# A change to a kernel

A Trainium2 kernel in raw Bass. Each change is traced through the code before it is run; then its result is given, and at the end why.

## The inputs

From the reference program:

~~~python
D_MODEL = 2048
BATCH = 1
SEQ = 512
DEPTH = 1
PLE_DIM = 256
MLA_HEADS = 8
QK_NOPE = 128
QK_ROPE = 64
V_HEAD = 128
Q_LORA = 512
KV_LORA = 256
ROPE_THETA = 10000.0
Q_BLOCK = 128
SGU_GROUPS = 8
SGU_GROUP_DIM = 128
CHUNK = 128
MLA_WIDTH = MLA_HEADS * V_HEAD
SGU_WIDTH = SGU_GROUPS * SGU_GROUP_DIM
MIX_WIDTH = MLA_WIDTH + SGU_WIDTH
OFF_CKV = Q_LORA
OFF_KR = Q_LORA + KV_LORA
OFF_U = OFF_KR + QK_ROPE
OFF_V = OFF_U + SGU_WIDTH
IN_COLS = OFF_V + SGU_WIDTH
PEER_HEADS = 8
PEER_KEYS = 128
PEER_QDIM = 256
PEER_TOPK = 16
N_EXPERTS = PEER_KEYS * PEER_KEYS
EPS = 1e-6
kernel_name = "hymba_mla_sgu_peer_ple_block"
_drawn_inputs = setup_inputs
def setup_inputs(seed: int = 0) -> dict:
    key = jax.random.key(seed)
    ks = iter(jax.random.split(key, 40))
    def nrm(shape, scale):
        return jax.random.normal(next(ks), shape, dtype=jnp.float32) * scale
    def gain(shape):
        return 1.0 + nrm(shape, 0.02)
    L = DEPTH
    x = nrm((BATCH, SEQ, D_MODEL), 1.0)
    p = nrm((DEPTH, BATCH, SEQ, PLE_DIM), 1.0)
    positions = (jax.random.randint(next(ks), (BATCH, 1), 0, 4096, dtype=jnp.int32)
                 + jnp.arange(SEQ, dtype=jnp.int32)[None, :])
    return {
        "x": x,
        "p": p,
        "positions": positions,
        "g_mix": gain((L, D_MODEL)),
        "w_in": nrm((L, D_MODEL, IN_COLS), D_MODEL ** -0.5),
        "g_cq": gain((L, Q_LORA)),
        "w_uq": nrm((L, Q_LORA, MLA_HEADS * (QK_NOPE + QK_ROPE)), Q_LORA ** -0.5),
        "g_ckv": gain((L, KV_LORA)),
        "w_ukv": nrm((L, KV_LORA, MLA_HEADS * (QK_NOPE + V_HEAD)), KV_LORA ** -0.5),
        "g_ln_sgu": gain((L, SGU_GROUPS, SGU_GROUP_DIM)),
        "b_ln_sgu": nrm((L, SGU_GROUPS, SGU_GROUP_DIM), 0.02),
        "w_sgu": nrm((L, SGU_GROUPS, CHUNK, CHUNK), CHUNK ** -0.5),
        "b_sgu": gain((L, SGU_GROUPS, CHUNK)),
        "g_out_attn": gain((L, MLA_WIDTH)),
        "g_out_sgu": gain((L, SGU_WIDTH)),
        "w_out": nrm((L, MIX_WIDTH, D_MODEL), MIX_WIDTH ** -0.5),
        "g_ffn": gain((L, D_MODEL)),
        "w_peer_q": nrm((L, D_MODEL, PEER_HEADS * PEER_QDIM), D_MODEL ** -0.5),
        "peer_k1": nrm((L, PEER_HEADS, PEER_KEYS, PEER_QDIM // 2), (PEER_QDIM // 2) ** -0.5),
        "peer_k2": nrm((L, PEER_HEADS, PEER_KEYS, PEER_QDIM // 2), (PEER_QDIM // 2) ** -0.5),
        "peer_u": nrm((L, N_EXPERTS, D_MODEL), D_MODEL ** -0.5),
        "peer_v": nrm((L, N_EXPERTS, D_MODEL), PEER_HEADS ** -0.5),
        "g_ple": gain((L, D_MODEL)),
        "w_ple_gate": nrm((L, D_MODEL, D_MODEL), D_MODEL ** -0.5),
        "w_ple_proj": nrm((L, PLE_DIM, D_MODEL), PLE_DIM ** -0.5),
        "g_final": gain((D_MODEL,)),
    }
def setup_inputs(seed=0):
    import zlib
    import numpy as np
    out = dict(_drawn_inputs(seed))
    spreads = {}
    factors = {'g_cq': 3.633,
     'g_ckv': 2.765,
     'g_ln_sgu': 23.554,
     'b_ln_sgu': 25.01,
     'b_sgu': 16.718,
     'g_out_attn': 10.805,
     'g_out_sgu': 11.006,
     'g_ffn': 10.756,
     'g_ple': 64.0,
     'g_final': 7.494}
    for name, (base, spread) in spreads.items():
        noise = np.random.default_rng([zlib.crc32(name.encode()), seed]).standard_normal(out[name].shape)
        drawn = base * np.exp(spread * noise) if base else spread * noise
        out[name] = __import__('jax').numpy.asarray(drawn.astype(out[name].dtype))
    for name, factor in factors.items():
        out[name] = (out[name] * factor).astype(out[name].dtype)
    return out
~~~

## The kernel

This version passes the check below. Parts that the changes do not touch are left out, as marked.

~~~python
import math
import concourse.bass as bass
from concourse import mybir
from contextlib import ExitStack, contextmanager
P = 128
T = 512
NT = T // P
D = 2048
KD = D // P
HEADS = 8
ROPE_D = 64
QL, KVL = 512, 256
KQ, KKV = QL // P, KVL // P
SGU_TILES = 8
TOPK = 16
KEYS = 128
EPS = 1e-6
BT = 16
# ... lines 19 to 24 left out
B_PICKS = TOPK // PARTS
# ... lines 26 to 44 left out
for _j in range(PICKS):
    _at = _j % 3 if _j < U_PICKS - LATE else 2 if _j < U_PICKS else 3 + _j % 2
    ROW_USED.append(max([j for j in range(_j) if ROW_AT[j] == _at], default=-1))
# ... lines 48 to 53 stand in the diff
def two_pi_parts():
    parts, left = [], 2 * PI
    for _ in range(3):
        scale = 2.0 ** (8 - math.frexp(left)[1])
        parts.append(math.floor(left * scale) / scale)
# ... lines 59 to 61 left out
STREAM = [("v", [1, 1, 1, 4] * 2), ("c", [1] * 7), ("u", [1] * 8), ("uq", [4] * 3), ("ukv", [8] * 2),
          ("out", [1] * 16), ("head", [1] * (2 + HEAD_U) * HEADS), ("pu", [1] * (KEYS - ROUTE_U)), ("pv", [2] * KEYS),
          ("proj", [8] * 2), ("gate", [1] * 14 + [2] * 2)]
S0 = {}
# ... lines 66 to 68 left out
    S0[_name] = _n
# ... lines 70 to 90 left out
        self.eng, self.sem, self.base, self.k = eng, sem, 0, 0
# ... lines 92 to 104 left out
def trunk_layer(nc, a, stream, out, gates_dram, pre_dram):
    F, R, U32, I32 = mybir.dt.float32, mybir.dt.float32r, mybir.dt.uint32, mybir.dt.int32
# ... lines 107 to 110 left out
    KB = 1024
    def at(name, shape, dt, offset):
        return nc.alloc_sbuf_tensor_at(name, [P] + shape, dt, offset=base + offset)
    H0, A0, RING0, W0, M0, C0 = 0, 32 * KB, 96 * KB, 144 * KB, 176 * KB, 192 * KB
    hT = at("hT", [KD, T], F, H0)
    vtok = at("vtok", [NT, 1024], F, H0)
    cT = at("cT", [7, T], F, H0 + 16 * KB)
    perm = at("perm", [P], F, H0 + 30 * KB)
    ln_stats = at("ln_stats", [8, 6], F, H0 + 30 * KB + 512)
# ... lines 120 to 125 stand in the diff
    kT = at("kT", [HEADS, T], F, A0 + 24 * KB)
    vA = at("vA", [NT, 1024], F, A0 + 40 * KB)
    ckvH = at("ckvH", [KKV, T], R, A0 + 56 * KB)
    ckvL = at("ckvL", [KKV, T], R, A0 + 60 * KB)
    raw = [at(f"raw{i}", [2048], F, RING0 + 8 * KB * i) for i in range(2)]
    raw += [at(f"raw{2 + i}", [2048], F, A0 + (32 + 8 * i) * KB) for i in range(2)]
    wH = [at(f"wH{i}", [2048], R, RING0 + (16 + 8 * i) * KB) for i in range(2)]
    wL = [at(f"wL{i}", [2048], R, RING0 + (32 + 8 * i) * KB) for i in range(2)]
    mixT = at("mixT", [KD, T], F, W0)
    cqH = at("cqH", [KQ, T], R, W0)
    cqL = at("cqL", [KQ, T], R, W0 + 8 * KB)
# ... lines 137 to 157 left out
    krT = at("krT", [T], F, M0 + 8 * KB)
    rstdB = at("rstdB", [T], F, M0 + 10 * KB)
# ... lines 160 to 177 left out
    tmp = [at(f"tmp{i}", [T], F, C0 + 2 * KB * i) for i in range(2)]
# ... lines 179 to 210 left out
    with ctx:
        ps = ctx.enter_context(nc.psum_tensor("ps", [P, 8, 512], F))
        def sem(name):
            return ctx.enter_context(nc.semaphore(name))
# ... lines 215 to 219 left out
        hi_ready, lo_ready, tile_done = sem("hi_ready"), sem("lo_ready"), sem("tile_done")
        dve_step, pool_step = sem("dve_step"), sem("pool_step")
        consts_ready, ones_ready, ws_masked = sem("consts_ready"), sem("ones_ready"), sem("ws_masked")
# ... lines 223 to 229 stand in the diff
        angle_ready, trig_ready = sem("angle_ready"), sem("trig_ready")
# ... lines 231 to 236 stand in the diff
        h_mixed, a_read = sem("h_mixed"), sem("a_read")
        tok_done, tok_ready, u_scaled, sgu_scaled = sem("tok_done"), sem("tok_ready"), sem("u_scaled"), sem("sgu_scaled")
# ... lines 239 to 242 left out
        keys_loaded = sem("keys_loaded")
# ... lines 244 to 261 left out
        row_summed, row_mean, row_root, row_diag, row_spread = (
            sem("row_summed"), sem("row_mean"), sem("row_root"), sem("row_diag"), sem("row_spread"))
        out_ready, out_stored = sem("out_ready"), sem("out_stored")
        block = ctx.enter_context(nc.Block())
# ... lines 266 to 271 stand in the diff
        _at = 0
        for name, k in (("mix", 16), ("cq", 4), ("ckv", 2), ("sgu", 8), ("attn", 8), ("ffn", 16), ("ple", 16), ("final", 16)):
            N_SQ[name] = _at
            _at += k
# ... lines 276 to 282 stand in the diff
        def _(sp):
            def load(n, src, parity):
                if isinstance(n, int):
                    sp.wait_ge(lo_ready, RAW_PREV[n] + 1)
                    parity = raw_at(n)
                else:
                    sp.wait_ge(lo_ready, n - 1)
                sp.dma_start(raw[parity][:, :], src).then_inc(raw_loaded[parity], 16)
            sp.dma_start(raw[0][:, 0:1024], stream["v"][0, :, 0:1024]).then_inc(first_loaded, 16)
            sp.dma_start(gains[:, :], a["gains"]).then_inc(gains_loaded, 16)
            for i in range(8):
                sp.dma_start(hT[:, 2 * i:2 * i + 2, :], a["x"][:, 2 * i:2 * i + 2, :]).then_inc(x_loaded[i], 16)
# ... lines 295 to 325 left out
            for c in range(KEYS - GROUP, KEYS):
                load(nu + c, stream["pu"][c, :, :], c % 2)
                if c == KEYS - GROUP:
                    for b in range(2):
                        sp.wait_ge(gates_added[b], 16 * NTD * TOPK * HEADS // 2)
                    sp.wait_ge(b_loaded, 32 * SETS)
                load_chunk(c - KEYS + GROUP, c % 2)
            def load_value(v):
                if v == 4:
                    sp.wait_ge(tile_done, CUM[S0["pv"] - 1])
# ... lines 336 to 354 left out
            for v in range(KEYS - GROUP + 2, KEYS):
                load_value(v)
                if v == KEYS - 3:
                    sp.wait_ge(tile_done, CUM[S0["pv"] + GROUP * (NGROUPS - 1) - 1])
# ... lines 359 to 364 left out
            for half in range(2):
                t = slice(256 * half, 256 * half + 256)
                for i in range(4):
                    sp.wait_ge(out_ready, 16 * half + 4 * i + 4)
                    sp.dma_start(out[:, 4 * i:4 * i + 4, t], hT[:, 4 * i:4 * i + 4, t]).then_inc(out_stored, 16)
            sp.wait_ge(out_stored, 16 * 8)
        @block.gpsimd
        def _(pool):
# ... lines 373 to 377 left out
            for dst, src in ((ident[:, :], a["consts"][:, 0:128]), (iota[:, :], a["consts"][:, 128:128 + TOPK])):
                pool.dma_start(dst, src).then_inc(consts_loaded, 16)
            pool.dma_start(tok_base[:, :], a["consts"][:, 386:390]).then_inc(consts_loaded, 16)
            pool.wait_ge(act_lo, 8)
# ... lines 382 to 387 left out
            pool.wait_ge(act_lo, KD)
# ... lines 389 to 395 left out
            for i in range(fills):
# ... lines 397 to 401 left out
                if i == 11:
                    pool.wait_ge(v_ready, 4)
                    pool.dma_start(krT[:, :].bitcast(I32), a["pos"].partition_broadcast(P)).then_inc(pos_loaded, 16)
            for b in range(2):
                pool.wait_ge(gates_zeroed[b], 16 * ((fills + 1 - b) // 2))
# ... lines 407 to 415 stand in the diff
            def add_gates(n):
                h, r = divmod(n, NTD * TOPK)
# ... lines 418 to 424 left out
                pool.indirect_dma_start(
                    out=gates_flat, out_offset=bass.IndirectOffsetOnAxis(ap=idx_d[0:m, t, c:c + 1], axis=0),
                    in_=gates_r[0:m, t, c:c + 1], in_offset=None, compute_op=ALU.add).then_inc(gates_added[h % 2], 16)
# ... lines 428 to 442 left out
            def apply_gates(c, b):
                pool.wait_ge(pre_loaded[b], (c - b) * 8 + 16)
                pool.wait_ge(gates_loaded[b], (c - b) * 8 + 16)
                nc.gpsimd.tensor_tensor(pre_in[b][:, :], pre_in[b][:, :], gate_in[b][:, :], ALU.mult).then_inc(act_gated, 1)
# ... lines 447 to 466 left out
        def _(act):
            A = nc.scalar.activation
            def hi(n, parity, used, late=0):
# ... lines 470 to 475 left out
                if not (isinstance(used, int) and used <= 0):
                    act.wait_ge(tile_done, used)
                A(wH[parity][:, :], raw[at_n][:, :], ACT.Copy).then_inc(hi_ready, 1)
            def square(name, k, src):
                n = N_SQ[name] + k
                if not (isinstance(n, int) and n < 2):
                    act.wait_ge(sq_added, n - 1)
                A(sq[k0(k) % 2][:, :], src, ACT.Square).then_inc(sq_ready, 1)
            def root(name):
                act.wait_ge(mean_ready, NORMS[name] + 1)
                dst = rstd_of(name)
                A(dst[:, :], dst[:, :], ACT.Sqrt).then_inc(root_ready, 1)
# ... lines 488 to 497 stand in the diff
                return k if isinstance(k, int) else 0
            act.wait_ge(first_loaded, 16)
            A(wH[0][:, 0:1024], raw[0][:, 0:1024], ACT.Copy).then_inc(first_hi, 1)
            act.wait_ge(gains_loaded, 16)
            def first_hi_of(k):
                act.wait_ge(x_loaded[k // 2], 16)
                gain_hi("mix", k)
# ... lines 505 to 507 left out
            A(wH[0][:, 1024:2048], raw[0][:, 1024:2048], ACT.Copy).then_inc(hi_ready, 1)
# ... lines 509 to 519 left out
            A(causalR[:, :], rstd[:, 0:P], ACT.Copy).then_inc(consts_ready, 1)
# ... lines 521 to 526 left out
            for cb in range(2):
# ... lines 528 to 533 left out
                for tt in range(NT):
                    act.wait_ge(tile_done, 7 * cb + 4 + tt)
                    A(vtok[:, tt, cb * 512:cb * 512 + 512], ps[:, tt, :], ACT.Gelu_apprx_tanh,
                      scale=rtok[:, tt:tt + 1]).then_inc(v_gelu, 1)
# ... lines 538 to 546 left out
            for m in range(8):
# ... lines 548 to 560 left out
                if m == 6:
                    act.wait_ge(c_scaled, KQ + KKV)
                    for k in range(KQ):
                        A(cqH[:, k, :], cT[:, k, :], ACT.Copy).then_inc(act_hi, 1)
# ... lines 565 to 570 left out
            for s in range(3):
                n = S0["uq"] + s
                hi(n + 1, (n + 1) % 2, CUM[n - 1])
                if s == 0:
                    for k in range(KKV):
                        A(ckvH[:, k, :], cT[:, KQ + k, :], ACT.Copy).then_inc(act_hi, 1)
                for m in range(4):
                    t = 4 * s + m
                    if t < SGU_TILES:
                        act.wait_ge(sgu_ready, t + 1)
                        square("sgu", t, mixT[:, 8 + t, :])
                    act.wait_ge(tile_done, CUM[n - 1] + m + 1)
                    A(qT[:, t, :], ps[:, 4 + t % 4, :], ACT.Copy).then_inc(uq_copied, 1)
            for s in range(2):
                n = S0["ukv"] + s
                hi(n + 1, (n + 1) % 2, CUM[n - 1])
                for m in range(8):
# ... lines 588 to 595 stand in the diff
                    hi(S0["out"] + 1, 1, CUM[S0["out"] - 1])
                if n < ITEMS:
                    w = P * (n % NT + 1)
# ... lines 599 to 601 left out
                    A(prob[n % 2][:, 0:w], ps[:, n % 3, 0:w], ACT.Exp, bias=nbias[:, n:n + 1], scale=SCALE,
                      accum_out=rsum[:, n:n + 1]).then_inc(exp_done, 1)
                m = n - 2
                if 0 <= m < ITEMS:
                    w = P * (m % NT + 1)
                    act.wait_ge(pt_done, m + 1)
                    if m >= 2:
# ... lines 609 to 630 stand in the diff
                A(sq[j][:, :], hT[:, 2 * i + j, :], ACT.Square).then_inc(sq_ready, 1)
            mixed_square(0, 0)
# ... lines 633 to 641 left out
            for k in range(KD - 1):
                act.wait_ge(a_read, k + 1)
# ... lines 644 to 658 left out
            def head(h, b, i, m, first=False):
# ... lines 660 to 666 left out
                act.wait_ge(tile_done, at_n(0))
                A(pqT[b][:, 0, :], ps[:, 0, :], ACT.Copy).then_inc(pq_copied, 1)
# ... lines 669 to 672 left out
                act.wait_ge(tile_done, at_n(1))
                A(pqT[b][:, 1, :], ps[:, 1, :], ACT.Copy).then_inc(pq_copied, 1)
# ... lines 675 to 685 left out
            for r in range(4):
                act.wait_ge(b_tok_done, r + 1)
                A(b_early[:, 4 * r:4 * r + 4, TA:T], ps[:, r, :].rearrange("p (a b) -> p a b", a=4), ACT.Copy).then_inc(b_tok_early, 1)
# ... lines 689 to 715 left out
            def bring_set(i):
                h, r = divmod(i, PARTS)
                dst = slice(i * BT, (i + 1) * BT)
                src = slice(h * TOPK + r * B_PICKS, h * TOPK + (r + 1) * B_PICKS)
# ... lines 720 to 784 left out
            def gate_tile(i, j):
# ... lines 786 to 792 left out
                A(sq[j][:, :], hT[:, 2 * i + j, :], ACT.Square).then_inc(sq_ready, 1)
# ... lines 794 to 800 left out
            for half in range(2):
                t = slice(256 * half, 256 * half + 256)
                for j in range(2):
                    n = 14 + 2 * half + j
                    act.wait_ge(g_scaled, n + 1)
                    A(tmp[j][:, t], tmp[j][:, t], ACT.Sigmoid).then_inc(sig_done, 1)
                    act.wait_ge(h_gated, n + 1)
                    act.wait_ge(sq_added, N_SQ["final"] - 1 + n)
                    A(sq[j][:, t], hT[:, 14 + j, t], ACT.Square).then_inc(sq_ready, 1)
                row_root_of(2 + half, slice(2 * half, 2 * half + 2))
        @block.vector
        def _(dve):
# ... lines 813 to 816 left out
            def lo(n, parity):
                dve.wait_ge(hi_ready, n + 1)
                src = raw[raw_at(n) if isinstance(n, int) else parity]
                V.tensor_tensor(wL[parity][:, :], src[:, :], wH[parity][:, :].bitcast(F), ALU.subtract).then_inc(lo_ready, 1)
            def add_square(name, k, first=False, par=None):
# ... lines 822 to 828 left out
                else:
                    dve.wait_ge(sq_added, n)
                    V.tensor_tensor(ssum[:, :], ssum[:, :], s[:, :], ALU.add).then_inc(sq_added, 1)
            def mean_of(name, width, bank):
                dst = rstd_of(name)
                dve.wait_ge(sum_done, NORMS[name] + 1)
                V.tensor_scalar(dst[:, :], ps[:, bank, :], 1.0 / width, EPS, ALU.mult, ALU.add).then_inc(mean_ready, 1)
            def row_mean_of(n, width, bank, t):
                dve.wait_ge(row_summed, n)
                V.tensor_scalar(rtok[:, t], ps[:, bank, t], 1.0 / width, EPS, ALU.mult, ALU.add).then_inc(row_mean, 1)
            def row_inverse(n, t, diag=diag):
# ... lines 840 to 843 left out
                V.tensor_tensor(diag[:, t, :], ident[:, :].unsqueeze(1).to_broadcast([P, count, P]),
                                rtok[:, t].unsqueeze(2).to_broadcast([P, count, P]), ALU.mult).then_inc(row_diag, 1)
            def inverse_root(name, width, bank):
                mean_of(name, width, bank)
                dst = rstd_of(name)
# ... lines 849 to 866 stand in the diff
                                       ALU.mult, ALU.subtract).then_inc(act_lo, 1)
            def token_rms(n, bank):
# ... lines 869 to 871 left out
            V.tensor_tensor(wL[0][:, 0:1024], raw[0][:, 0:1024], wH[0][:, 0:1024].bitcast(F), ALU.subtract).then_inc(first_lo, 1)
            gain_lo("mix", 0)
            gain_lo("mix", 1)
            dve.wait_ge(hi_ready, 1)
            V.tensor_tensor(wL[0][:, 1024:2048], raw[0][:, 1024:2048], wH[0][:, 1024:2048].bitcast(F),
                            ALU.subtract).then_inc(lo_ready, 1)
            gain_lo("mix", 2)
# ... lines 879 to 899 left out
            def layer_norm(t):
# ... lines 901 to 918 left out
                V.tensor_tensor(v, v, sgu_rows[:, 2, :, :].rearrange("p a b -> p (a b)"), ALU.add).then_inc(v_ready, 1)
# ... lines 920 to 928 left out
            def angle(dst, quarter):
# ... lines 930 to 935 left out
                src = tmp[0]
                for part in two_pi_parts():
                    st.did(V.scalar_tensor_tensor(dst[:, :], tmp[1][:, :], -part, src[:, :], ALU.mult, ALU.add))
                    st.settle()
                    src = dst
# ... lines 941 to 947 left out
            for m in range(8):
# ... lines 949 to 970 left out
                if m == 6:
                    for k in range(KQ):
                        dve.wait_ge(act_hi, N_SC["cq"] + k + 1)
                        V.tensor_tensor(cqL[:, k, :], cT[:, k, :], cqH[:, k, :].bitcast(F), ALU.subtract).then_inc(act_lo, 1)
                dve.wait_ge(tile_done, CUM[n])
                V.tensor_tensor(mixT[:, 8 + m, :], ps[:, 4 + m % 2, :], rstd[:, :], ALU.mult).then_inc(u_scaled, 1)
            for s in range(3):
                lo(S0["uq"] + s + 1, (S0["uq"] + s + 1) % 2)
                if s == 0:
                    for k in range(KKV):
                        dve.wait_ge(act_hi, N_SC["ckv"] + k + 1)
                        V.tensor_tensor(ckvL[:, k, :], cT[:, KQ + k, :], ckvH[:, k, :].bitcast(F), ALU.subtract).then_inc(act_lo, 1)
                if s == 2:
                    continue
                for g in range(4 * s, 4 * s + 4):
# ... lines 986 to 988 left out
                    else:
                        dve.wait_ge(sgu_ready, g - 1)
# ... lines 991 to 996 left out
                    V.tensor_tensor(mixT[:, 8 + g, :], mixT[:, 8 + g, :], tmp[g % 2][:, :], ALU.mult).then_inc(sgu_ready, 1)
# ... lines 998 to 1000 left out
            def rope(j, src, dst):
                st.did(V.tensor_tensor(tmp[0][:, :], src, cosT[:, :], ALU.mult))
                dve.wait_ge(swap_done, j + 1)
                st.did(V.tensor_tensor(tmp[1][:, :], ps[:, 2 + j % 2, :], sinT[:, :], ALU.mult))
                st.settle()
                V.tensor_tensor(dst, tmp[0][:, :], tmp[1][:, :], ALU.add).then_inc(rope_ready, 1)
            dve.wait_ge(trig_ready, 2)
            dve.wait_ge(sgu_ready, 8)
            rope(0, cT[:, 6, :], krT[:, :])
            lo(S0["ukv"] + 1, (S0["ukv"] + 1) % 2)
            inverse_root("sgu", 1024, 0)
            for j in range(4):
# ... lines 1013 to 1022 stand in the diff
                    lo(S0["out"] + 1, 1)
                if n < ITEMS:
                    w = P * (n % NT + 1)
                    dve.wait_ge(score_done, n + 1)
                    st.did(V.reduce_max(smax[:, n:n + 1], ps[:, n % 3, 0:w], AX))
                    st.settle()
                    V.tensor_scalar(nbias[:, n:n + 1], smax[:, n:n + 1], -SCALE, None, ALU.mult).then_inc(nbias_ready, 1)
                if n >= 1:
                    m = n - 1
                    w = P * (m % NT + 1)
                    dve.wait_ge(exp_done, m + 1)
# ... lines 1034 to 1066 stand in the diff
            add_square("ffn", 1)
            with dve.Fori(1, 7) as i:
                for j in range(2):
                    residual(i, j)
                    add_square("ffn", 2 * i + j, par=j)
            residual(7, 0)
            add_square("ffn", 14)
            lo(S0["out"] + 16, 0)
            for k in range(KD - 1):
                gain_lo("ffn", k)
            residual(7, 1, split=False)
            add_square("ffn", 15)
# ... lines 1079 to 1406 left out
        def _(pe):
            mm = nc.tensor.matmul
            def three(out, wh, wl, xh, xl, start, stop):
                mm(out, wh, xh, start=start, stop=False)
                mm(out, wh, xl, start=False, stop=False)
                return mm(out, wl, xh, start=False, stop=stop)
# ... lines 1413 to 1429 left out
            def tile(n, parity, bank, order=range(KD), waits=None, after=None, t=slice(0, T)):
                pe.wait_ge(lo_ready, n + 1)
                for j, k in enumerate(order):
                    if waits is not None:
                        pe.wait_ge(act_lo, waits + j + 1)
                    w = slice(k * P, (k + 1) * P)
                    ins = three(ps[:, bank, t], wH[parity][:, w], wL[parity][:, w], aH[:, k, t], aL[:, k, t],
                                j == 0, j == KD - 1)
                    if after is not None and j < KD - 1:
                        after(ins, j)
                ins.then_inc(tile_done, 1)
# ... lines 1441 to 1487 left out
            def spatial(g):
                if g >= 4:
                    pe.wait_ge(sgu_ready, g - 3)
# ... lines 1491 to 1494 left out
            def swap(j, src):
                mm(ps[:, 2 + j % 2, :], perm[:, :], src, start=True, stop=True).then_inc(swap_done, 1)
            pe.wait_ge(v_ready, 4)
            pe.wait_ge(ws_masked, 1)
            pe.wait_ge(mean_ready, NORMS["ckv"] + 1)
            for g in range(4):
                spatial(g)
            pe.wait_ge(act_lo, N_SC["cq"] + KQ)
            pe.wait_ge(u_scaled, 8)
            for s in range(3):
                n = S0["uq"] + s
                pe.wait_ge(lo_ready, n + 1)
                for m in range(4):
# ... lines 1508 to 1515 left out
                    ins.then_inc(tile_done, 1)
                    if s == 0:
                        spatial(4 + m)
            pe.wait_ge(sgu_ready, 8)
            pe.wait_ge(perm_loaded, 32)
            swap(0, cT[:, 6, :])
            for s in range(2):
                n = S0["ukv"] + s
                pe.wait_ge(lo_ready, n + 1)
                if s == 0:
                    pe.wait_ge(act_lo, N_SC["ckv"] + KKV)
                for m in range(8):
# ... lines 1528 to 1531 left out
                    for k in range(KKV):
                        if s == 0:
                            w = slice(k * 1024 + m * P, k * 1024 + (m + 1) * P)
                            ins = three(ps[:, 4 + m % 4, :], wH[n % 2][:, w], wL[n % 2][:, w], ckvH[:, k, :], ckvL[:, k, :], k == 0, k == 1)
                        else:
                            w = slice(k * 1024 + (m // 4) * 512, k * 1024 + (m // 4) * 512 + 512)
                            t = slice((m % 4) * P, (m % 4 + 1) * P)
                            ins = three(ps[:, 4 + m % 4, :], ckvH[:, k, t], ckvL[:, k, t], wH[n % 2][:, w], wL[n % 2][:, w], k == 0, k == 1)
                    ins.then_inc(tile_done, 1)
                    if s == 0 and m == 0:
                        norm_sum("sgu", 0)
                    if s == 0 and m % 2 == 1:
                        j = m // 2
                        pe.wait_ge(uq_copied, 9 + j)
                        if j >= 1:
# ... lines 1547 to 1553 stand in the diff
                if n < ITEMS:
                    h, qt = divmod(n, NT)
                    w = P * (qt + 1)
# ... lines 1557 to 1566 stand in the diff
                    pe.wait_ge(p_ready, m + 1)
                    if m >= 2:
                        pe.wait_ge(pt_copied, m - 1)
# ... lines 1570 to 1574 left out
                if 0 <= m < ITEMS:
                    h, qt = divmod(m, NT)
                    pe.wait_ge(pt_copied, m + 1)
                    if qt == 0 and h >= 2:
                        pe.wait_ge(o_copied, h - 1)
                    for j in range(qt + 1):
                        s = slice(j * P, (j + 1) * P)
                        ins = mm(ps[:, 5 + h % 2, qt * P:(qt + 1) * P], vA[:, j, h * P:(h + 1) * P], probT[m % 2][:, s],
                                 start=j == 0, stop=j == qt)
                    ins.then_inc(pv_done, 1)
            pe.wait_ge(lo_ready, S0["out"] + 2)
            together = KD // 2 + 1
            order = [(i, j) for i in range(together) for j in range(2)] + \
                    [(i, j) for j in range(2) for i in range(together, KD)]
# ... lines 1589 to 1611 stand in the diff
                    if isinstance(h, int) and h == 0:
                        pe.wait_ge(keys_loaded, 16)
                    elif isinstance(h, int) and h == 1:
# ... lines 1615 to 1617 left out
                for t in range(NT):
                    ts = slice(t * P, (t + 1) * P)
                    ins = mm(ps[:, 2 + 2 * b + s, ts], pqT[b][:, s, ts], keys[:, h, s, :], start=True, stop=True)
# ... lines 1621 to 1626 left out
            def head_slots(h, b, first=False, last=False):
                n = S0["head"] + HS * h
                for s in range(2):
                    if first:
                        pe.wait_ge(h_mixed, 15 + s)
                    else:
                        pe.wait_ge(pq_copied, 2 * h + s - 1)
                    tile(n + s, s, s, waits=N_SC["ffn"] if first and s == 0 else None)
# ... lines 1635 to 1639 left out
                for s in range(1, HEAD_U):
                    if last and s == HEAD_U - 1:
                        pe.wait_ge(rep_ready, 1)
                        pe.wait_ge(pq_copied, 2 * HEADS)
                        pe.wait_ge(tops_done, HEADS - 1)
# ... lines 1645 to 1708 left out
            for s in range(2):
                n = S0["proj"] + s
                pe.wait_ge(lo_ready, n + 1)
                for m in range(8):
# ... lines 1713 to 1719 left out
                    ins.then_inc(tile_done, 1)
# ... lines 1721 to 1723 left out
            pe.wait_ge(act_lo, N_SC["ple"] + KD)
# ... lines 1725 to 1730 left out
            for half in range(2):
                t = slice(256 * half, 256 * half + 256)
                for j in range(2):
                    pe.wait_ge(lo_ready, S0["gate"] + 15 + j)
                    if half == 0:
                        pe.wait_ge(g_scaled, 13 + j)
                    for k in range(KD):
                        w = slice(k * P, (k + 1) * P)
                        ins = three(ps[:, 2 * half + j, t], wH[j][:, w], wL[j][:, w], aH[:, k, t], aL[:, k, t], k == 0, k == KD - 1)
                        if k == KD - 1:
                            ins.then_inc(tile_done, 1)
                        if (half, j, k) == (1, 0, 10):
                            row_sums("final", 16, 7, slice(0, 2))
                        if (half, j, k) == (1, 0, KD - 1):
# ... lines 1745 to 1751 stand in the diff
    from concourse.bass_utils import run_bass_kernel_spmd
    v = {k: np.asarray(x) for k, x in inputs.items()}
    w_in = v["w_in"][0]
    off_kr, off_u, off_v = QL + KVL, QL + KVL + ROPE_D, QL + KVL + ROPE_D + 1024
    def tiles(w):
# ... lines 1757 to 1761 left out
    uq = v["w_uq"][0].reshape(QL, HEADS, 128 + ROPE_D)
    ukv = v["w_ukv"][0].reshape(KVL, HEADS, 256)
# ... lines 1764 to 1810 left out
~~~

## The check

Each version is built for the chip and then run in the instruction-level simulator with its race detector on. The run must end, and the outputs must be finite and agree with the reference within bounds. A version can fail by a data race, a semaphore race, a deadlock, NaN or inf, wrong values, a read of memory that it has not written, or a refusal by the build. The simulator fills memory that was never written with NaN and refuses most reads of bytes that still belong to an earlier tile.

## Change 1, to the kernel above

~~~diff
--- before.py
+++ after.py
@@ -48,6 +48,7 @@
     ROW_TURN.append(1 + ROW_AT.count(_at))
     ROW_AT.append(_at)
 WARM = 14
+SGU_ORDER = [4, 5, 6, 7, 0, 1, 2, 3]
 SCALE = float(128 + ROPE_D) ** -0.5
 PI = math.pi
 PI_BELOW = 3.1415925
@@ -120,6 +121,9 @@
     ln_mv = at("ln_mv", [8, 2], F, H0 + 30 * KB + 704)
     ln_rstd = at("ln_rstd", [8], F, H0 + 30 * KB + 768)
     freq = at("freq", [2], F, H0 + 30 * KB + 800)
+    ropeQ = at("ropeQ", [HEADS, T], R, H0)
+    ropeKH = at("ropeKH", [T], R, H0 + 16 * KB)
+    ropeKL = at("ropeKL", [T], R, H0 + 18 * KB)
     aH = at("aH", [KD, T], R, A0)
     aL = at("aL", [KD, T], R, A0 + 32 * KB)
     qT = at("qT", [12, T], F, A0)
@@ -223,7 +227,7 @@
         causal_built = sem("causal_built")
         sq_ready, sq_added, sum_done, mean_ready, root_ready, rstd_ready = (
             sem("sq_ready"), sem("sq_added"), sem("sum_done"), sem("mean_ready"), sem("root_ready"), sem("rstd_ready"))
-        act_scaled, act_hi, act_lo = sem("act_scaled"), sem("act_hi"), sem("act_lo")
+        act_hi, act_lo = sem("act_hi"), sem("act_lo")
         v_gelu, ln_var, ln_std, v_ready, u_gelu = sem("v_gelu"), sem("ln_var"), sem("ln_std"), sem("v_ready"), sem("u_gelu")
         c_copied, c_scaled = sem("c_copied"), sem("c_scaled")
         mix_done, sgu_ready = sem("mix_done"), sem("sgu_ready")
@@ -231,6 +235,9 @@
         pos_loaded = sem("pos_loaded")
         uq_copied, swap_done, rope_ready = sem("uq_copied"), sem("swap_done"), sem("rope_ready")
         kv_copied = sem("kv_copied")
+        attn_hi, attn_lo, attn_root = sem("attn_hi"), sem("attn_lo"), sem("attn_root")
+        mix_scaled, mix_summed = sem("mix_scaled"), sem("mix_summed")
+        rope_hi, rope_lo = sem("rope_hi"), sem("rope_lo")
         score_done, nbias_ready, exp_done, p_ready = sem("score_done"), sem("nbias_ready"), sem("exp_done"), sem("p_ready")
         pt_done, pt_copied, pv_done, o_copied = sem("pt_done"), sem("pt_copied"), sem("pv_done"), sem("o_copied")
         x_again = sem("x_again")
@@ -266,6 +273,8 @@
         a_tok = ps[:, 0:4, :].rearrange("p b (c d) -> p (b c) d", c=4)
         def rstd_of(name):
             return {"cq": rstdL, "ckv": rstdL, "sgu": rstdB}.get(name, rstd)
+        def head_rows(h):
+            return slice(64 * (h % 2), 64 * (h % 2) + 64)
         def gain(name, k):
             return gains[:, GAINS[name] + k:GAINS[name] + k + 1]
         N_SQ = {}
@@ -276,7 +285,7 @@
         NORMS = {"mix": 0, "cq": 1, "ckv": 2, "sgu": 3, "attn": 4, "ffn": 4, "ple": 5, "final": 6}
         N_SC = {}
         _at = 0
-        for name, k in (("mix", 16), ("cq", 4), ("ckv", 2), ("sgu", 8), ("attn", 8), ("ffn", 16), ("ple", 16)):
+        for name, k in (("mix", 16), ("cq", 4), ("ckv", 2), ("sgu", 8), ("ffn", 16), ("ple", 16)):
             N_SC[name] = _at
             _at += k
         @block.sync
@@ -407,9 +416,12 @@
             pool.wait_ge(rope_ready, 5)
             pool.wait_ge(sgu_ready, 8)
             pool.wait_ge(act_lo, N_SC["sgu"])
-            for i in range(4):
+            for i in (3, 0, 1, 2):
+                if i == 0:
+                    pool.wait_ge(score_done, HEADS * NT)
                 pool.dma_start(hT[:, 4 * i:4 * i + 4, :], a["x"][:, 4 * i:4 * i + 4, :]).then_inc(x_again, 16)
             pool.wait_ge(act_lo, N_SC["ffn"])
+            pool.wait_ge(attn_lo, HEADS)
             pool.dma_start(keys[:, :, :, :], a["keys"]).then_inc(keys_loaded, 16)
             pool.dma_start(gain_row[:, :], a["ffn_row"].partition_broadcast(P)).then_inc(gain_row_loaded, 16)
             gates_flat = gates_dram.rearrange("e (t o) -> (e t) o", o=1)
@@ -488,10 +500,6 @@
             def row_root_of(n, t):
                 act.wait_ge(row_mean, n)
                 A(rtok[:, t], rtok[:, t], ACT.Sqrt).then_inc(row_root, 1)
-            def split_hi(name, order, dst):
-                for j, k in enumerate(order):
-                    act.wait_ge(act_scaled, j + 1)
-                    A(dst[:, k, :], tmp[j % 2][:, :], ACT.Copy).then_inc(act_hi, 1)
             def gain_hi(name, k):
                 A(aH[:, k, :], hT[:, k, :], ACT.Copy, scale=gain(name, k)).then_inc(act_hi, 1)
             def k0(k):
@@ -588,8 +596,20 @@
                     act.wait_ge(tile_done, CUM[n - 1] + m + 1)
                     dst = kT[:, m, :] if s == 0 else vA[:, m % 4, 512 * (m // 4):512 * (m // 4) + 512]
                     A(dst, ps[:, 4 + m % 4, :], ACT.Copy).then_inc(kv_copied, 1)
+                    if (s, m) == (0, 3):
+                        act.wait_ge(rope_ready, 1)
+                        act.wait_ge(sgu_ready, 8)
+                        A(ropeKH[:, :], krT[:, :], ACT.Copy).then_inc(rope_hi, 1)
+                    if s == 1:
+                        r = head_rows(m)
+                        act.wait_ge(rope_ready, 2 + m // 2)
+                        A(ropeQ[r, m, :], qT[r, 8 + m // 2, :], ACT.Copy).then_inc(rope_hi, 1)
                     if s == 0 and m == 1:
                         root("sgu")
+            def attn_head(h):
+                act.wait_ge(o_copied, h + 1)
+                square("attn", h, mixT[:, h, :])
+                A(aH[:, h, :], mixT[:, h, :], ACT.Copy, scale=gain("attn", h)).then_inc(attn_hi, 1)
             ITEMS = HEADS * NT
             for n in range(ITEMS + 3):
                 if n == 6:
@@ -609,22 +629,18 @@
                         act.wait_ge(pv_done, m - 1)
                     A(probT[m % 2][:, 0:w], ps[:, 3 + m % 2, 0:w], ACT.Copy).then_inc(pt_copied, 1)
                 if n >= 5 and (n - 5) % NT == 3:
-                    h = (n - 5) // NT
-                    act.wait_ge(o_copied, h + 1)
-                    square("attn", h, mixT[:, h, :])
-            for h in range((ITEMS + 2 - 5 - 3) // NT + 1, HEADS - 1):
-                act.wait_ge(o_copied, h + 1)
-                square("attn", h, mixT[:, h, :])
-            act.wait_ge(pv_done, ITEMS)
-            act.wait_ge(sgu_scaled, 8)
-            for g in range(SGU_TILES):
-                A(aH[:, 8 + g, :], mixT[:, 8 + g, :], ACT.Copy).then_inc(act_hi, 1)
-                if g == 0:
-                    act.wait_ge(o_copied, HEADS)
-                    square("attn", HEADS - 1, mixT[:, HEADS - 1, :])
-                if g == 4:
-                    row_root_of(1, slice(0, NT))
-            split_hi("attn", range(8), aH)
+                    attn_head((n - 5) // NT)
+                if 18 <= n < 18 + SGU_TILES:
+                    g = SGU_ORDER[n - 18]
+                    act.wait_ge(sgu_scaled, 8)
+                    act.wait_ge(rope_lo, 1 + HEADS)
+                    act.wait_ge(score_done, 16)
+                    A(aH[:, 8 + g, :], mixT[:, 8 + g, :], ACT.Copy).then_inc(act_hi, 1)
+            for h in range((ITEMS + 2 - 5 - 3) // NT + 1, HEADS):
+                attn_head(h)
+            row_root_of(1, slice(0, NT))
+            act.wait_ge(row_spread, 1)
+            A(rstdB[:, :], ps[:, 7, :], ACT.Copy).then_inc(attn_root, 1)
             def mixed_square(i, j):
                 act.wait_ge(h_mixed, 2 * i + j + 1)
                 act.wait_ge(sq_added, N_SQ["ffn"] - 1 + 2 * i + j)
@@ -849,18 +865,6 @@
                 dve.wait_ge(root_ready, NORMS[name] + 1)
                 V.reciprocal(dst[:, :], dst[:, :]).then_inc(rstd_ready, 1)
                 dve.wait_ge(rstd_ready, NORMS[name] + 1)
-            def scale_split(name, tiles, hi_dst, lo_dst):
-                def low(j):
-                    dve.wait_ge(act_hi, N_SC[name] + j + 1)
-                    k = tiles[j][0]
-                    V.tensor_tensor(lo_dst[:, k, :], tmp[j % 2][:, :], hi_dst[:, k, :].bitcast(F), ALU.subtract).then_inc(act_lo, 1)
-                for j, (k, src, g, r) in enumerate(tiles):
-                    if j >= 2:
-                        dve.wait_ge(act_lo, N_SC[name] + j - 1)
-                    V.scalar_tensor_tensor(tmp[j % 2][:, :], src, g, r[:, :], ALU.mult, ALU.mult).then_inc(act_scaled, 1)
-                    if j >= 1:
-                        low(j - 1)
-                low(len(tiles) - 1)
             def gain_lo(name, k):
                 dve.wait_ge(act_hi, N_SC[name] + k + 1)
                 V.scalar_tensor_tensor(aL[:, k, :], hT[:, k, :], gain(name, k), aH[:, k, :].bitcast(F),
@@ -1013,10 +1017,24 @@
                 dve.wait_ge(uq_copied, 9 + j)
                 dve.wait_ge(rope_ready, 1 + j)
                 rope(1 + j, qT[:, 8 + j, :], qT[:, 8 + j, :])
-            for g in range(SGU_TILES):
-                V.scalar_tensor_tensor(mixT[:, 8 + g, :], mixT[:, 8 + g, :], gain("sgu", g), rstdB[:, :],
-                                       ALU.mult, ALU.mult).then_inc(sgu_scaled, 1)
+            def rope_low(h):
+                dve.wait_ge(rope_hi, 2 + h)
+                r, other = head_rows(h), head_rows(h + 1)
+                V.tensor_tensor(ropeQ[other, h, :], qT[r, 8 + h // 2, :], ropeQ[r, h, :].bitcast(F), ALU.subtract).then_inc(rope_lo, 1)
+            dve.wait_ge(rope_ready, 5)
+            dve.wait_ge(rope_hi, 1)
+            V.tensor_tensor(ropeKL[:, :], krT[:, :], ropeKH[:, :].bitcast(F), ALU.subtract).then_inc(rope_lo, 1)
+            for h in range(5):
+                rope_low(h)
             lo(S0["out"], 0)
+            def sgu_lo(i):
+                g = SGU_ORDER[i]
+                dve.wait_ge(act_hi, N_SC["sgu"] + i + 1)
+                V.tensor_tensor(aL[:, 8 + g, :], mixT[:, 8 + g, :], aH[:, 8 + g, :].bitcast(F), ALU.subtract).then_inc(act_lo, 1)
+            def attn_low(h):
+                dve.wait_ge(attn_hi, h + 1)
+                V.scalar_tensor_tensor(aL[:, h, :], mixT[:, h, :], gain("attn", h), aH[:, h, :].bitcast(F),
+                                       ALU.mult, ALU.subtract).then_inc(attn_lo, 1)
             ITEMS = HEADS * NT
             for n in range(ITEMS + 1):
                 if n == 8:
@@ -1034,33 +1052,43 @@
                     st.did(V.reciprocal(rinv[:, m:m + 1], rsum[:, m:m + 1]))
                     st.settle()
                     V.tensor_scalar(prob[m % 2][:, 0:w], prob[m % 2][:, 0:w], rinv[:, m:m + 1], None, ALU.mult).then_inc(p_ready, 1)
+                if 5 <= n + 4 < HEADS:
+                    rope_low(n + 4)
+                if 22 <= n < 26:
+                    sgu_lo(n - 22)
+                if 0 <= n - 9 < SGU_TILES:
+                    g = n - 9
+                    V.scalar_tensor_tensor(mixT[:, 8 + g, :], mixT[:, 8 + g, :], gain("sgu", g), rstdB[:, :],
+                                           ALU.mult, ALU.mult).then_inc(sgu_scaled, 1)
                 if n >= NT + 4 and n % NT == 0 or n == ITEMS:
                     for h in ([n // NT - 2] if n < ITEMS else [HEADS - 2, HEADS - 1]):
                         dve.wait_ge(pv_done, NT * (h + 1))
                         V.tensor_copy(mixT[:, h, :], ps[:, 5 + h % 2, :]).then_inc(o_copied, 1)
                         if h >= 1:
                             add_square("attn", h - 1, first=h == 1)
-            def sgu_lo(g):
-                dve.wait_ge(act_hi, N_SC["sgu"] + g + 1)
-                V.tensor_tensor(aL[:, 8 + g, :], mixT[:, 8 + g, :], aH[:, 8 + g, :].bitcast(F), ALU.subtract).then_inc(act_lo, 1)
-            sgu_lo(0)
+            sgu_lo(4)
+            sgu_lo(5)
             add_square("attn", HEADS - 1)
-            for g in range(1, 3):
-                sgu_lo(g)
+            sgu_lo(6)
+            sgu_lo(7)
+            attn_low(0)
             row_mean_of(1, 1024, 7, slice(0, NT))
-            for g in range(3, 5):
-                sgu_lo(g)
+            for h in range(1, 5):
+                attn_low(h)
             row_inverse(1, slice(0, NT))
-            for g in range(5, 8):
-                sgu_lo(g)
-            dve.wait_ge(row_spread, 1)
-            scale_split("attn", [(k, mixT[:, k, :], gain("attn", k), ps[:, 7, :]) for k in range(8)], aH, aL)
+            for h in range(5, HEADS):
+                attn_low(h)
             dve.wait_ge(x_again, 64)
+            dve.wait_ge(attn_root, 1)
             def residual(i, j, split=True):
                 if split:
                     lo(S0["out"] + 2 * i + j + 1, (j + 1) % 2)
                 dve.wait_ge(tile_done, CUM[S0["out"] + j] + 2 * i)
-                V.tensor_tensor(hT[:, 2 * i + j, :], hT[:, 2 * i + j, :], ps[:, j, :], ALU.add).then_inc(h_mixed, 1)
+                V.tensor_tensor(tmp[j][:, :], ps[:, 2 + j, :], rstdB[:, :], ALU.mult).then_inc(mix_scaled, 1)
+                dve.wait_ge(mix_scaled, 2 * i + j + 1)
+                V.tensor_tensor(tmp[j][:, :], tmp[j][:, :], ps[:, j, :], ALU.add).then_inc(mix_summed, 1)
+                dve.wait_ge(mix_summed, 2 * i + j + 1)
+                V.tensor_tensor(hT[:, 2 * i + j, :], hT[:, 2 * i + j, :], tmp[j][:, :], ALU.add).then_inc(h_mixed, 1)
             residual(0, 0, split=False)
             add_square("ffn", 0, first=True)
             residual(0, 1)
@@ -1547,7 +1575,6 @@
                             pe.wait_ge(rope_ready, j)
                         swap(1 + j, qT[:, 8 + j, :])
             pe.wait_ge(kv_copied, 16)
-            pe.wait_ge(rope_ready, 5)
             pe.wait_ge(mean_ready, NORMS["sgu"] + 1)
             ITEMS = HEADS * NT
             for n in range(ITEMS + 3):
@@ -1557,10 +1584,13 @@
                     t = slice(qt * P, w)
                     if n >= 3:
                         pe.wait_ge(exp_done, n - 2)
-                    r = slice(64 * (h % 2), 64 * (h % 2) + 64)
+                    r = head_rows(h)
                     o = ps[:, n % 3, 0:w]
                     mm(o, qT[:, h, t], kT[:, h, 0:w], start=True, stop=False)
-                    mm(o, qT[r, 8 + h // 2, t], krT[r, 0:w], start=False, stop=False)
+                    if qt == 0:
+                        pe.wait_ge(rope_lo, 2 + h)
+                    mm(o, ropeQ[:, h, t], ropeKH[:, 0:w], start=False, stop=False)
+                    mm(o, ropeQ[r, h, t], ropeKL[r, 0:w], start=False, stop=False)
                     mm(ps[:, n % 3, t], identR[:, :], causalR[:, :], start=False, stop=True).then_inc(score_done, 1)
                 m = n - 2
                 if 0 <= m < ITEMS:
@@ -1589,23 +1619,33 @@
             for i, j in order:
                 k = OUT_ORDER[i]
                 w = slice(k * P, (k + 1) * P)
-                if j == 0:
+                if j == 0 and k >= 8:
                     pe.wait_ge(act_lo, N_SC["sgu"] + i + 1)
-                ins = three(ps[:, j, :], wH[j][:, w], wL[j][:, w], aH[:, k, :], aL[:, k, :], i == 0, i == KD - 1)
+                if j == 0 and k < 8:
+                    pe.wait_ge(attn_lo, k + 1)
+                ins = three(ps[:, j if k >= 8 else 2 + j, :], wH[j][:, w], wL[j][:, w], aH[:, k, :], aL[:, k, :], i % 8 == 0, i % 8 == 7)
                 if i == KD - 1:
                     ins.then_inc(tile_done, 1)
-                if (i, j) == (0, 1):
+                if (i, j) == (4, 1):
                     row_sums("attn", 8, 7, slice(0, NT))
-                if (i, j) == (2, 0):
+                if (i, j) == (8, 1):
                     row_spread_out(1, 7, slice(0, NT))
+            def out_tile(n, j, last=False):
+                pe.wait_ge(lo_ready, n + 1)
+                for k in range(KD):
+                    w = slice(k * P, (k + 1) * P)
+                    ins = three(ps[:, 2 + j if k < 8 else j, :], wH[j][:, w], wL[j][:, w], aH[:, k, :], aL[:, k, :], k % 8 == 0, k % 8 == 7)
+                    if last and k < KD - 1:
+                        ins.then_inc(a_read, 1)
+                ins.then_inc(tile_done, 1)
             with pe.Fori(1, 7) as i:
                 for j in range(2):
                     pe.wait_ge(h_mixed, 2 * i + j - 1)
-                    tile(S0["out"] + 2 * i + j, j, j)
+                    out_tile(S0["out"] + 2 * i + j, j)
             pe.wait_ge(h_mixed, 13)
-            tile(S0["out"] + 14, 0, 0)
+            out_tile(S0["out"] + 14, 0)
             pe.wait_ge(h_mixed, 14)
-            tile(S0["out"] + 15, 1, 1, after=lambda ins, j: ins.then_inc(a_read, 1))
+            out_tile(S0["out"] + 15, 1, last=True)
             def scores(h, b, s):
                 pe.wait_ge(pq_copied, 2 * h + s + 1)
                 if s == 0:
@@ -1745,7 +1785,7 @@
                             row_spread_out(2, 7, slice(0, 2), diag_out)
             row_sums("final", 18, 6, slice(2, 4))
             row_spread_out(3, 6, slice(2, 4), diag_out)
-OUT_ORDER = list(range(8, 16)) + list(range(8))
+OUT_ORDER = list(range(12, 16)) + list(range(8, 12)) + list(range(8))
 def kernel(**inputs):
     import numpy as np
     import concourse.bacc as bacc
~~~

### Trace

1. The diff in order.
 - `SGU_ORDER` is added.
 - `ropeQ` (16 KB at H0), `ropeKH` (H0+16 KB) and `ropeKL` (H0+18 KB) are added.
 - `act_scaled` goes; eight semaphores come.
 - `head_rows` is added; "attn" leaves `N_SC`.
 - Pool reloads x in the order 3,0,1,2 and gains waits on `score_done` 32 and `attn_lo` 8.
 - ACT loses `split_hi` and gains rope copies, `attn_head`, `aH` copies at items 18 to 25, and a copy of bank 7 into `rstdB`.
 - DVE loses `scale_split`, gains `rope_low`, moves sgu scaling and four of the lows into the loop, and `residual` becomes three instructions.
 - PE loses a `rope_ready` wait, scores use the split rope operands, and out tiles use banks 0/1 and 2/3.
 - `OUT_ORDER` changes.

2. Do the new H0 buffers overwrite live bytes? `ropeQ` covers `vtok` (0 to 16 KB). Its first ACT write waits `rope_ready` 2 and follows a `sgu_ready` 8 wait, so every spatial product is done. `ropeKH` and `ropeKL` cover `cT` tiles 0 and 1. Those were read for `cqH` on ACT itself and for `cqL` on DVE, before `rope_ready` 1 in DVE's FIFO. `cT[:, 6]` lies at 28 to 30 KB, untouched. Closed by `act.wait_ge(rope_ready, 1)` and `act.wait_ge(sgu_ready, 8)`.

3. Does the x reload hit them? Load i=3 writes 24 to 32 KB, among others `cT` 4, 5, 6 and `perm`. The printed waits on `rope_ready` 5 and `act_lo` 22 precede it. Loads 0, 1, 2 write 0 to 24 KB, after `score_done` 32, when all rope matmuls have completed. DVE waits `x_again` 64, all four loads. Scores do not need `hT`, so no cycle forms.

4. Rope contents. `krT` was formerly read at both `[0:64]` and `[64:128]` for alternate heads, so it holds both copies. For h=0, r is 0:64: ACT writes `ropeQ[0:64,0]`; `rope_low` writes the difference to `ropeQ[64:128,0]`. The 128-row product gives q_hi·k_hi plus q_lo·k_hi, and the 64-row one adds q_hi·k_lo. For h=7, r is 64:128 and the reverse holds. All 128 rows are written before use.
 Is the shifted output legal? Both inputs start in one quadrant; the Trainium skill's Vector page judges input and output start quadrants separately and names only differing input quadrants as a hang hazard. The operands are in range.

5. Rope counts. `rope_hi`: 1 for K, then 2+h. `rope_lo`: 1 for K, then 2+h, total 9. PE waits 2+h at `qt == 0`. `rope_low` 0 to 4 come before the loop, 5, 6, 7 at DVE n=1, 2, 3. Head 5 starts at item 20, so no circularity. ACT waits `rope_ready` 2+m//2 in ukv pass 1; swaps 1 to 4 sit in pass 0 and DVE's ropes depend on earlier copies. `rope_low(4)` needs ACT m=4, which needs PE ukv pass 1, whose `lo` was issued before the ropes. No deadlock.

6. Does removing `pe.wait_ge(rope_ready, 5)` expose banks 2 and 3? DVE reads swap results there. Item 0 writes bank 0 and then waits `rope_lo` 2, which follows DVE's own wait on `rope_ready` 5. Bank 2 is first written at item 2, bank 3 later. Closed.

7. Early `aH`/`aL` writes. `aH[12..15]` is at A0+24 to 32 KB, `kT` heads 0 to 3: `score_done` 16 covers items 0 to 15. `aH[8..11]` is `qT[8..11]`: `rope_lo` 9 covers its last readers, the swaps being earlier. `aH[h]`, h<8, is `qT[h]`: `o_copied` h+1 follows `pv_done` 4(h+1), hence that head's scores. `aL[12..15]`, at A0+56 to 64 KB, is `ckvH`/`ckvL`, finished before attention. `aL[8..11]` and `aL[4..7]` are `vA`, `aL[0..3]` is `kT[4..7]`; all are written after DVE's `pv_done` 32. Closed.

8. Loop progress. sgu scaling runs at DVE n=9 to 16; ACT n=18 waits `sgu_scaled` 8. That needs only `exp_done` 16, issued already. DVE n=22 waits `act_hi` 23, made at ACT n=18; n=25 waits 26, made at n=21. ACT n=8 waits `o_copied` 1 at DVE n=8, whose `pv_done` 4 needs the copy of ACT n=5. ACT n=32 waits `o_copied` 7, needing `pv_done` 28 and the ACT n=29 copy. Then the range gives (26)//4+1 = 7, head 7 only. Square 6 needs adds through head 4, done at n=28. No cycle.

9. Tail order. PE i=0 to 7 uses k=12..15, 8..11, matching `SGU_ORDER` and `act_lo` 23 to 30. `row_sums` comes at i=4, after which i=5 and on need `sgu_lo` 5 to 7. DVE: lows 4, 5, add 7, lows 6, 7, `attn_low(0)`, row mean. PE reaches `row_sums` with low 4 done. At i=8 it needs `attn_lo` 1, issued before the row mean; the spread follows `row_inverse`. ACT supplies the root, then copies bank 7 into `rstdB`, whose old readers ended at `sgu_scaled` 8. DVE waits `attn_root` 1. The chain runs through. With "attn" out, `N_SC["ffn"]` is 30, equal to the increments made.

10. PSUM and values. Banks 0, 1 held the last scores and 3, 4 the transposes; PE's `p_ready` 32 and `pt_copied` 32 waits retire them, and bank 2's item 29 too. Each of the four banks gets its own start at i%8==0 and stop at 7. The Trainium skill's PSUM page says a first matmul clears bits for its whole bank; here each group owns its bank. Out = sgu sum + attn sum × `rstdB`, equal to scaling per token before the product.

11. `residual` reuse. Trip (0,0) reads banks 0 and 2 after `tile_done`; waits 1 and 1 order the three steps. (1,0) rewrites `tmp[0]` after a PE tile that waited `h_mixed` 1; in the middle, (3,1) has waits at 8 and its tile waited `h_mixed` 6, residual (2,1). The last, (7,1), follows `h_mixed` 14. The same waits protect banks j and 2+j. `a_read` still gets 15 increments, `tile_done` 16 in all for out.

12. `rstdB` and `tmp` now live through the residuals. Could the `keys` or `gain_row` loads, released at `attn_lo` 8, overwrite them? Their addresses are left out, so this is a residual doubt. Added waits on `attn_lo` cover the `mixT` readers.

13. Weighing: no fault follows from printed lines. The riskiest access is ACT's early write of `aH` over `kT`/`qT`, closed by `score_done` 16 and `rope_lo` 9; unseen placement near `rstdB` remains. A pass is the forecast.

Verdict before the run: it passes the check (chance of passing: 80 in 100).

### Result

The version passed the check. It also gave the right result on a Trainium2 chip.

## Why change 1 passed

A near version failed with a data race:

~~~text
RaceCondition: Single-core race (core 0)
WRITE(keys_81) without proper synchronization with prior op READ(mixT_75) which is Activation instruction #236, but this WRITE is only synchronized with Activation instructions through #235. The current op is SDMA packets on SWDGE queue 0 (qPoolDynamic) engines 0,1,2,3,4,5,6,7,8,9,10,11,12,13,14,15 (#35 on engine 0).
Prior Instruction I-3986 : ACT Activation out=[dt.float32r@aH_60_set+3584:[[8192, 128], [1, 512]]] in=[dt.float32@mixT_75_set+3584:[[8192, 128], [1, 512]], 0, dt.float32@gains_154_set+71:[[86, 128], [1, 1]], 0] func=ActivationFunctionType.Copy  update:S[attn_hi]++1
[cut]
~~~

From that version to this one (the hunks that bear on the fault; 3 others are left out):

~~~diff
--- before.py
+++ after.py
@@ -422,4 +422,5 @@
                 pool.dma_start(hT[:, 4 * i:4 * i + 4, :], a["x"][:, 4 * i:4 * i + 4, :]).then_inc(x_again, 16)
             pool.wait_ge(act_lo, N_SC["ffn"])
+            pool.wait_ge(attn_lo, HEADS)
             pool.dma_start(keys[:, :, :, :], a["keys"]).then_inc(keys_loaded, 16)
             pool.dma_start(gain_row[:, :], a["ffn_row"].partition_broadcast(P)).then_inc(gain_row_loaded, 16)
~~~

The weak place is the `keys` load on the Pool queue. The near version's message shows that `keys_81` overwrites bytes of `mixT_75`; the printed code omits the address of `keys`. In this change `mixT` heads are still read late. `attn_head` squares `mixT[:, h, :]` and then copies it, scaled, into `aH`, and `attn_low` reads it again.

In the near version the last wait ahead of that load is `pool.wait_ge(act_lo, N_SC["ffn"])`. With "attn" gone from `N_SC` that is 16+4+2+8 = 30, met by `sgu_lo(7)`. DVE issues that after `add_square("attn", HEADS - 1)`, which covers ACT's head 7 square (likely #235) but not the copy behind it. The message names that copy: #236, offset 3584 = 7 × 512, updating `attn_hi`, with ordering only "through #235".

The added `pool.wait_ge(attn_lo, HEADS)` closes it. `attn_low(7)` waits `attn_hi` 8, so both that copy and DVE's own last `mixT` read are finished. The ordering rule comes from the message and the code's semaphores. Of the near diff, only this line is printed; the 3 hunks left out are marked as not bearing on the fault. This version gave the right result on the chip; no chip run of the near version is shown.

The trace in hindsight. Step 12 decided it, in one clause: "Added waits on `attn_lo` cover the `mixT` readers"; it did not work out why `act_lo` 30 falls short. Its doubt about the loads hitting `rstdB` or `tmp`, which rested on left-out addresses, did not show up in the checked run.

False, step 1: "eight semaphores come"; seven do: `attn_hi`, `attn_lo`, `attn_root`, `mix_scaled`, `mix_summed`, `rope_hi`, `rope_lo`.

False, step 8: "That needs only `exp_done` 16"; DVE's trip n=16 also waits `score_done` 17 before the scaling, and trip 12 waited `pv_done` 8. No cycle follows. Loose, step 5: "issued before the ropes" holds for ropes 1 to 4 only, since `lo(S0["ukv"] + 1, ...)` comes after `rope(0, ...)`; `rope(0, ...)` needs nothing from ukv pass 1, so the conclusion stands. Step 9's row-sum and spread chain rests on left-out helpers.

To carry over. When a split moves from a shared counter to a new semaphore, recheck each DMA that reuses the source buffer: the old count may now be met while the last reader on another engine is still pending.
